# Two-layer mixer with RWKV recurrence, MLA and GQA attention, gated outputs

A Trainium2 kernel in Tile, and a series of changes to it. Each change is traced through the code, then its result is given.

For each of two layers, head normalises xs into the split operands hh and hl, zphase prepares the recurrence inputs in DRAM, rwkv walks twelve chunks, mla and gqa attend, and tail merges the gated branches. Projections are generators: tiles() strings 22 of them together as steps, and pace(n) advances steps n calls at a time so that their matmuls fill gaps in the recurrence. Each of these 22 projections accumulates in PSUM banks of tag "g" (two slots), is evacuated into an "st" tile and is stored to zb_d or g_d; inside gemm_steps it also advances side, which computes modulation parts in the single bank of tag "m". Inside in_line() every matmul gets an ordering edge to the matmul traced before it. tc.issue_after() adds edges behind one given matmul. All other order comes from tracked tile accesses and from slots, which tiles of one tag take in the order in which the code first writes them.

## The inputs

The reference program's inputs, by name, type and shape:

~~~text
x: float32 [1, 512, 1024]
c: float32 [1, 1024]
ctx: float32 [1, 256, 1024]
c_ctx: float32 [1024]
ada_w: float32 [2, 1024, 3072]
ada_b: float32 [2, 3072]
norm_g: float32 [2, 1024]
w_in: float32 [2, 1024, 7584]
a_mu_prev: float32 [2, 1792]
a_mu_next: float32 [2, 1792]
a_w0: float32 [2, 2, 512]
a_w_up: float32 [2, 2, 64, 512]
a_a0: float32 [2, 2, 512]
a_a_up: float32 [2, 2, 64, 512]
a_k_k: float32 [2, 512]
a_k_a: float32 [2, 512]
a_r_k: float32 [2, 8, 64]
a_gn_g: float32 [2, 512]
a_gn_b: float32 [2, 512]
b_q_ln: float32 [2, 256]
b_kv_ln: float32 [2, 128]
b_w_uq: float32 [2, 256, 768]
b_w_ukv: float32 [2, 128, 1024]
b_qn_g: float32 [2, 96]
b_kn_g: float32 [2, 96]
c_qn_g: float32 [2, 64]
c_kn_g: float32 [2, 64]
c_sink: float32 [2, 8]
w_branch_out: float32 [2, 3, 512, 1024]
w_out: float32 [2, 1024, 1024]
~~~

## The kernel

This version passes the check below. Parts that the changes do not touch are left out, as marked.

~~~python
import math
from contextlib import ExitStack, contextmanager
from itertools import chain
import numpy as np
import concourse.bass as bass
import concourse.tile as tile
from concourse import mybir
F32 = mybir.dt.float32
F32R = mybir.dt.float32r
BF16 = mybir.dt.bfloat16
AF = mybir.ActivationFunctionType
ALU = mybir.AluOpType
AX = mybir.AxisListType
PSUM = bass.MemoryType.PSUM
DRAM = bass.MemoryType.DRAM
P = 128
T, NC, NL = 768, 256, 512
CTX, LAT = (0, NC), (NC, NL)
DM, KT = 1024, 8
NT = 60
T_R, T_K, T_V, T_WD, T_AD, T_GA = 0, 4, 8, 12, 13, 14
T_CQ, T_CKV, T_KR, T_GB, T_ZC, T_GC, T_ZG = 18, 20, 21, 22, 26, 32, 36
EPS, GN_EPS, NEG = 1e-6, 64e-5, -1e30
DECAY = math.exp(-0.5)
NCH = 12
GB, RB, CB = 2, 3, 2
FILL = (16, 40, (0, 1, 1))
NS, NG = 4, 3
PC = {}
_o = 0
for _n, _w in (("ada_b", 24), ("norm_g", 8), ("mup", 14), ("mun", 14), ("w0", 8), ("a0", 8), ("kk", 4),
               ("ka", 4), ("rk", 4), ("gng", 4), ("gnb", 4), ("qln", 2), ("kvln", 1)):
    PC[_n] = (_o, _w)
    _o += _w
NPP = _o
FC = {"bq": (0, 96), "bk": (96, 96), "cq": (192, 64), "ck": (256, 64), "sink": (320, 8)}
NFP = 328
CC = {}
# ... lines 39 to 43 left out
NCST = _o
def build(tc, A, out, dbg=None):
    nc = tc.nc
    V, S, G, TE, DMA = nc.vector, nc.scalar, nc.gpsimd, nc.tensor, nc.sync
    WD = nc.scalar
    es = ExitStack()
    cpool = es.enter_context(tc.tile_pool(name="const", bufs=1))
    wpool = es.enter_context(tc.tile_pool(name="wts", bufs=2))
    spool = es.enter_context(tc.tile_pool(name="stage", bufs=2))
    gps = es.enter_context(tc.tile_pool(name="gps", bufs=2, space=PSUM))
    rps = es.enter_context(tc.tile_pool(name="rps", bufs=2, space=PSUM))
    dpool = es.enter_context(tc.tile_pool(name="scr", bufs=1, space=DRAM))
    bands = {}
    @contextmanager
    def band(b):
        keep, mine = tc.cur_priority, bands.get(b, b * 1000000)
        tc.cur_priority = mine
        yield
        bands[b] = tc.cur_priority
        tc.cur_priority = keep
    def mark(label):
        if dbg is not None:
            dbg.append((label, nc.next_id()))
    cst = cpool.tile([P, NCST], F32, name="cst")
    DMA.dma_start(cst, A["cst"])
    C = {n: cst[:, o:o + w] for n, (o, w) in CC.items()}
    ident, bones, ones = C["ident"], C["bones"], C["ones"]
    kbias = cpool.tile([P, 3], F32, name="kbias")
# ... lines 72 to 75 left out
    win = cpool.tile([P, 3, P], BF16, name="win")
# ... lines 77 to 80 left out
    c2 = cpool.tile([P, KT, 2], F32, name="c2")
    DMA.dma_start(c2, A["c2"])
    sc2 = cpool.tile([P, KT, 2], F32, name="sc2")
# ... lines 84 to 86 left out
    sc4 = cpool.tile([P, KT, 4], F32R, name="sc4")
    V.tensor_copy(sc4[:, :, 0:2], sc2)
    V.tensor_tensor(sc4[:, :, 2:4], sc2, sc4[:, :, 0:2].bitcast(F32), ALU.subtract)
    def scr(name, shape):
        return dpool.tile(shape, F32, name=name)
    th_zg = [scr(f"thzg{l}", [24, P, T]) for l in range(2)]
    m_d = [scr(f"md{l}", [8, P, T]) for l in range(2)]
    yg_d = [scr(f"ygd{l}", [12, P, T]) for l in range(2)]
    g_d = [scr(f"gd{l}", [12, P, T]) for l in range(2)]
    zb_d = [scr(f"zbd{l}", [10, P, T]) for l in range(2)]
    x_d = scr("xd", [P, KT, T])
    ar_d = [scr(f"ard{l}", [P, NCH, 2, 8, 64]) for l in range(2)]
    bk_d = [scr(f"bkd{l}", [P, NCH, 8, 2, 64]) for l in range(2)]
    v_d = [scr(f"vd{l}", [64, NCH, 2, 8, 64]) for l in range(2)]
    tt_d = [scr(f"ttd{l}", [P, 8, NCH, 64]) for l in range(2)]
    bv_d = [scr(f"bvd{l}", [4, P, T]) for l in range(2)]
    line = {"on": False, "last": None}
    def queued(i):
        if line["on"] and line["last"] is not None:
            tc.add_manual_dep(i.ins, line["last"].name, mybir.DependencyInfo(
                mybir.DependencyClass.NoSync, mybir.DependencyReason.DATA), reason="line")
        line["last"] = i.ins
    @contextmanager
    def in_line():
        line["on"] = True
        yield
        line["on"] = False
    def mm(o, l, r, start=True, stop=True, **kw):
        queued(TE.matmul(o, l, r, start=start, stop=stop, **kw))
    def transpose(o, i, idn):
        queued(TE.transpose(o, i, idn))
    def split_w(src, shape, tag, bufs=2, pool=wpool, fbufs=4, eng=G, queue=WD):
        w32 = pool.tile(shape, F32, tag=tag + "f", name=tag + "f", bufs=fbufs)
        queue.dma_start(w32.rearrange("p a f -> p (a f)") if len(shape) > len(src.shape) else w32, src)
        wh = pool.tile(shape, F32R, tag=tag + "h", name=tag + "h", bufs=bufs)
        wl = pool.tile(shape, F32R, tag=tag + "l", name=tag + "l", bufs=bufs)
        S.copy(wh, w32)
        eng.tensor_tensor(wl, w32, wh.bitcast(F32), ALU.subtract)
        return wh, wl
    SERVE = -1
    def gemm_steps(src, nk, xh, xl, segs, bank=None, side=iter(())):
        ps = [(rps.tile([P, 512], F32, tag=bank, name="gc", bufs=CB) if bank and n == 512 else
               gps.tile([P, 512], F32, tag="g", name="g", bufs=GB))[:, 0:n] for (s0, n) in segs]
        for k0 in range(0, nk, 4):
            with band(SERVE):
                wh, wl = split_w(src[:, k0:k0 + 4, :], [P, 4, P], "w")
            for k in range(k0, k0 + 4):
                for (s0, n), p in zip(segs, ps):
                    for a, (wt, xt) in enumerate(((wh, xh), (wh, xl), (wl, xh))):
                        mm(p, wt[:, k - k0, :], xt[:, k, s0:s0 + n], start=(k == 0 and a == 0),
                           stop=(k == nk - 1 and a == 2))
                yield
            for _ in zip(range(1 + k0 // 4), side):
                pass
        return ps
    def gemm(*a, **kw):
        g = gemm_steps(*a, **kw)
        while True:
            try:
                next(g)
            except StopIteration as e:
                return e.value
    def ada(l, pp, mod, parts, engs, pool=None):
        o, w = PC["ada_b"]
        opts = dict(pool=pool, fbufs=12, bufs=3, queue=DMA) if pool else {}
        def bank(shape, name):
            if pool:
                return rps.tile(shape, F32, tag="c", name=name, bufs=CB)
            return gps.tile(shape, F32, tag="m", name=name, bufs=1)
        for q in parts:
            ps = bank([4, 512], "modps")
            for k in range(KT):
                with band(SERVE):
                    wh, wl = split_w(A["ada_w"][l, q, k], [P, 4, P], "w", eng=engs[k % len(engs)], **opts)
                    for i, wt in enumerate((wh, wl)):
                        mm(ps, sc4[:, k, :], wt.rearrange("p a f -> p (a f)"), start=(k == 0 and i == 0),
                           stop=(k == KT - 1 and i == 1))
                yield
            row = spool.tile([P, T], F32, tag="st", name="row", bufs=2)[0:4]
            V.tensor_copy(row[:, 0:512], ps)
# ... lines 167 to 171 left out
    def params(l):
        pp = cpool.tile([P, NPP], F32, tag="pp", name="pp", bufs=2)
        DMA.dma_start(pp, A["pp"][l])
        fp = cpool.tile([P, NFP], F32, tag="fp", name="fp", bufs=2)
        DMA.dma_start(fp, A["fp"][l])
        D = {n: pp[:, o:o + w] for n, (o, w) in PC.items()}
        der = cpool.tile([P, 14 + 8 + 8 + 4 + 4], F32, tag="der", name="der", bufs=2)
# ... lines 179 to 186 left out
        F = {n: fp[:, o:o + w] for n, (o, w) in FC.items()}
        return pp, D, F
    def psum_bcast(cols, tag="r"):
        return rps.tile([P, cols], F32, tag=tag, name="pr", bufs=RB)
    def head(l, xs, D, mod, hh, hl, more=iter(())):
        gs = cpool.tile([P, KT, 2], F32, tag="gs", name="gs", bufs=2)
        with tc.tile_pool(name="headp", bufs=2) as hp:
            acc = hp.tile([P, T], F32, name="acc", bufs=1)
            for k in range(KT):
                if k == 0:
                    S.activation(acc, xs[:, k, :], AF.Square)
                else:
                    sq = hp.tile([P, T], F32, tag="sq", name="sq")
                    S.activation(sq, xs[:, k, :], AF.Square)
                    (G if l == 0 else V).tensor_tensor(acc, acc, sq, ALU.add)
            rs = hp.tile([P, T], F32, name="rs", bufs=1)
# ... lines 203 to 207 left out
            for k in range(KT):
# ... lines 209 to 214 left out
                t = hp.tile([P, T], F32, tag="ht", name="ht")
# ... lines 216 to 221 left out
    EV, OD, ALL = slice(0, 64), slice(64, 128), slice(0, P)
    halves = (EV, OD)
    BOTH = (LAT, CTX)
    def nat(ap, d, s0, n, rows=ALL):
        if d == 0:
            return ap[rows, s0:s0 + n]
        return ap[rows, s0 + n - 1:(s0 - 1 if s0 else None):-1]
    def nat3(ap, d, s0, n, rows=ALL):
        return nat(ap, d, s0, n, rows).rearrange("p (c t) -> p c t", t=64)
    def zphase(l, D, hh, hl, last, DL):
        W = A["w_in"][l]
        segs_r = (LAT,) if last else BOTH
        def shifted(j, dst, segs):
            c0, mp, mn = D["c0"][:, j:j + 1], D["mup"][:, j:j + 1], D["mun"][:, j:j + 1]
            for (s0, n), p in zip(segs, gemm(W[j], KT, hh, hl, segs, "c")):
                S.activation(dst[:, s0:s0 + n], p, AF.Copy, scale=c0)
                V.scalar_tensor_tensor(dst[:, s0 + 1:s0 + n], p[:, 0:n - 1], mp, dst[:, s0 + 1:s0 + n],
                                       ALU.mult, ALU.add)
                V.scalar_tensor_tensor(dst[:, s0:s0 + n - 1], p[:, 1:n], mn, dst[:, s0:s0 + n - 1],
                                       ALU.mult, ALU.add)
        with tc.tile_pool(name="zp", bufs=1, reuse_waits="tile") as rp:
            def big(name, shape=None, bufs=1):
                return rp.tile(shape or [P, T], F32, tag=name, name=name, bufs=bufs)
            def tmp():
                return rp.tile([P, T], F32, tag="t3", name="t3", bufs=8)
# ... lines 247 to 264 left out
            for p in range(4):
                def c1(n, j=p):
                    return D[n][:, j:j + 1]
# ... lines 268 to 277 left out
                for d, src in enumerate((vT, vr)):
                    vt = tmp().rearrange("p (b c) -> p b c", c=P)
                    for (s0, n) in BOTH:
                        b0, nb = s0 // P, n // P
                        ps = rps.tile([P, nb, P], F32, tag="r", name="vps", bufs=RB)
# ... lines 283 to 285 left out
                    for h in range(2):
                        for par in range(2):
                            DMA.dma_start(v_d[l][:, h:NCH:2, par, 2 * p + d, :],
                                          vt[64 * h:64 * h + 64, :, 64 * par:64 * par + 64])
                ks = big("ks")
                for d in range(2):
# ... lines 292 to 299 left out
                    V.tensor_tensor_scan(cum, chunk, th, 0.0, ALU.mult, ALU.add)
                    Ep = big("Ep", [P, NCH, 65], 2)
                    G.memset(Ep[:, :, 0:1], 1.0)
                    cum3 = cum.rearrange("p (c t) -> p c t", t=64)
                    S.activation(Ep[:, :, 1:65], cum3, AF.Exp, scale=-DECAY)
                    V.tensor_copy(DL[:, :, 2 * p + d], Ep[:, :, 64])
                    Em = big("Em", [P, NCH, 64])
                    S.activation(Em, cum3, AF.Exp, scale=DECAY)
                    tha = tmp()
# ... lines 309 to 316 left out
                    at, rt = tmp(), tmp()
                    bk = big("bk", [P, NCH, 2, 64])
                    for (s0, n) in BOTH:
                        c, sl = slice(s0 // 64, (s0 + n) // 64), slice(s0, s0 + n)
# ... lines 321 to 331 left out
                    for par, rows in enumerate(halves):
                        DMA.dma_start(ar_d[l][rows, :, par, pd, :], at3[rows])
                        DMA.dma_start(ar_d[l][rows, rc0:NCH, 1 - par, pd, :], rt3[rows, rc0:NCH])
                    DMA.dma_start(bk_d[l][EV, :, pd], bk[EV])
                    for i in range(2):
# ... lines 337 to 356 left out
    def rwkv(l, D, last, DL, B, pace, zlast):
        segs_r = (LAT,) if last else BOTH
        with tc.tile_pool(name="rw", bufs=1, reuse_waits="tile") as rp:
            yo = rp.tile([P, 4, T], F32, name="yo")
            st = {"seen": set(), "S": None}
            parts, YB = {}, {}
            def scores(i):
                if i < NCH:
                    parts[i] = yield from rwkv_scores(l, last, rp, i)
            def invert(g):
                if g < NG:
                    YB[g] = rp.tile([P, 32, 64], F32, tag="YB", name="YB", bufs=2)
                    yield from rwkv_inverse(l, rp, g, YB[g])
            def rest(*gens):
                for g in gens:
                    for _ in g:
                        pass
            with band(B + 1):
                rest(scores(0), scores(1), invert(0))
            with band(B + 4), tc.issue_after(zlast):
                pace(FILL[1])
            with band(B + 1), in_line():
                ahead = iter(())
                for i in range(NCH):
                    if i % NS == 0:
                        rest(ahead)
                        ahead = invert(i // NS + 1)
                    nxt = scores(i + 2)
                    step = rwkv_step(l, last, i, yo, st, DL, rp, parts.pop(i), YB[i // NS])
                    for n in FILL[2]:
                        next(step, None)
                        next(nxt, None)
                        if i % NS == NS - 1:
                            next(ahead, None)
                        pace(n)
                    rest(step, nxt)
                    if i % NS < NS - 1:
                        next(ahead, None)
                mark('rwO'+str(l))
                readout(l, D, rp, yo, segs_r)
    def readout(l, D, rp, yo, segs):
        var = [rp.tile([P, 2, T], F32, tag="AR", name="var", bufs=4) for _ in range(2)]
        for (s0, n) in segs:
            sl = slice(s0, s0 + n)
            for p in range(4):
# ... lines 402 to 405 left out
                sq = rp.tile([P, 512], F32, tag="Rs", name="sq", bufs=1)[:, 0:n]
# ... lines 407 to 415 left out
        for p in range(4):
            for (s0, n) in segs:
                sl = slice(s0, s0 + n)
                ro = rp.tile([P, 2, 512], F32, tag="UV", name="ro", bufs=4)
# ... lines 420 to 427 left out
    def rwkv_scores(l, last, rp, i):
        mark('rwS'+str(l))
        has_r = i >= 4 or not last
        AR = rp.tile([P, 3, 8, 64], F32, tag="AR", name="AR", bufs=4)
        BK = rp.tile([P, 8, 2, 64], F32, tag="BK", name="BK", bufs=3)
        UV = rp.tile([P, 2, 8, 64], F32, tag="UV", name="UV", bufs=4)
# ... lines 434 to 442 left out
        def msk(m, rows):
            a = C[m][rows].unsqueeze(1)
            return a.to_broadcast([a.shape[0], 4, 64])
        TR = rp.tile([P, 8, 2, 64], F32, tag="TR", name="TR", bufs=3)
        BKs = rp.tile([P, 2, 8, 64], F32, tag="BKs", name="BKs", bufs=2)
        for q in range(2):
            pds = slice(4 * q, 4 * q + 4)
            pss = [rps.tile([P, 4, P], F32, tag="r", name="scps", bufs=RB) for _ in range(2)]
# ... lines 451 to 457 left out
            for par, rows in enumerate(halves):
                ps, oth, a0 = pss[par], halves[1 - par], 64 * par
                V.tensor_tensor(AR[oth, 2 * par, pds, :], ps[oth, :, a0:a0 + 64], msk("ms", oth), ALU.mult)
                if has_r:
                    V.tensor_tensor(TR[:, pds, par, :], ps[:, :, 64 - a0:128 - a0], msk("mi", ALL), ALU.mult)
            yield
            mark('rwS'+str(l))
        pss = [rps.tile([P, 8, 64], F32, tag="r", name="bkp", bufs=RB) for _ in range(2)]
        for pd in range(8):
# ... lines 467 to 471 left out
    def rwkv_inverse(l, rp, g, YB):
        mark('rwI'+str(l))
        TT = rp.tile([P, 8, NS, 64], F32, tag="TT", name="TT")
        cs = slice(g * NS, (g + 1) * NS)
# ... lines 476 to 478 left out
        inv = rp.tile([P, 1536], F32, tag="inv", name="inv")
        MB, tmp = inv[:, 0:1024], inv[:, 1024:1536]
        YK = YB[:, :, 32:64]
# ... lines 482 to 488 left out
        for j in range(30, 0, -1):
# ... lines 490 to 494 left out
            if j in (22, 12):
                yield
                mark('rwI'+str(l))
        V.transpose(YB[:, :, 0:32].rearrange("p n j -> p j n"), YK)
        mark('rwL'+str(l))
        V.transpose(MB.rearrange("p (n j) -> p n j", j=32), YB[:, :, 0:32])
        for b0 in (32, 96):
            S.copy(YB[b0:b0 + 32, :, 32:64], YB[b0:b0 + 32, :, 0:32])
        X13 = MB.rearrange("p (n j) -> p n j", j=32)
        yield
        mark('rwL'+str(l))
        for n0 in range(0, 32, 16):
            zp = rps.tile([P, 16, 32], F32, tag="r", name="zp", bufs=RB)
# ... lines 508 to 511 left out
            S.copy(z3, zp)
            yield
            mark('rwL'+str(l))
            yp = rps.tile([P, 16, 32], F32, tag="r", name="yp", bufs=RB)
            for n in range(16):
# ... lines 517 to 522 left out
    def rwkv_step(l, last, i, yo, st, DL, rp, parts, YB):
        mark('rwC'+str(l))
        AR, UV, TR, BKs = parts
        has_r = i >= 4 or not last
        if i == 0:
            for par, rows in enumerate(halves):
                G.memset(UV[rows, par], 0.0)
        else:
            S.copy(UV[EV, 0, :, :], st["S"][EV])
            V.tensor_copy(UV[OD, 1, :, :], st["S"][OD])
        S0 = st["S"]
        Rp = rps.tile([P, 8, 64], F32, tag="c", name="Rp", bufs=CB)
        for pd in range(8):
            for par, rows in enumerate(halves):
                mm(Rp[rows, pd, :], AR[:, 2 * par, pd, :], UV[:, par, pd, :])
        Rs = rp.tile([P, 8, 64], F32, tag="Rs", name="Rs", bufs=1)
        S.copy(Rs, Rp)
        yield
        mark('rwC'+str(l))
        Up = rps.tile([P, 8, 64], F32, tag="c", name="Up", bufs=CB)
        for pd in range(8):
            for rows in halves:
                mm(Up[rows, pd, :], YB[rows, NS * pd + i % NS, :], Rs[rows, pd, :])
        S.copy(UV[EV, 0, :, :], Up[EV])
        V.tensor_copy(UV[OD, 1, :, :], Up[OD])
        yield
        mark('rwC'+str(l))
        So = rp.tile([P, 8, 64], F32, tag="So", name="So", bufs=2)
        if i < NCH - 1:
            Sp = rps.tile([P, 8, 64], F32, tag="c", name="Sp", bufs=CB)
            for pd in range(8):
                for par, rows in enumerate(halves):
                    mm(Sp[rows, pd, :], BKs[:, par, pd, :], UV[:, par, pd, :])
            dl = DL[:, i, :].unsqueeze(2).to_broadcast([P, 8, 64])
            if i > 0:
                V.tensor_tensor(So, S0, Sp, ALU.add)
                V.tensor_tensor(So, So, dl, ALU.mult)
            else:
                V.tensor_tensor(So, Sp, dl, ALU.mult)
        st["S"] = So
        if has_r:
            Yp = rps.tile([P, 8, 64], F32, tag="r", name="Yp", bufs=RB)
            for pd in range(8):
                if i > 0:
                    for par, rows in enumerate(halves):
                        mm(Yp[rows, pd, :], S0[rows, pd, :], AR[rows, 1, pd, :], start=(pd == 0),
                           stop=False, skip_group_check=True)
            for pd in range(8):
                for par, rows in enumerate(halves):
                    mm(Yp[rows, pd, :], UV[:, par, pd, :], TR[:, pd, par, :], start=(i == 0 and pd == 0),
                       stop=True, skip_group_check=True)
            for d in range(2):
                t0 = i * 64 if d == 0 else ((3 - i) * 64 if i < 4 else (15 - i) * 64)
                o_ = yo[:, :, t0:t0 + 64] if d == 0 else yo[:, :, t0 + 63:(t0 - 1 if t0 else None):-1]
                if t0 in st["seen"]:
                    V.tensor_tensor(o_, o_, Yp[:, d:8:2, :], ALU.add)
                else:
                    S.copy(o_, Yp[:, d:8:2, :])
                    st["seen"].add(t0)
    def proj(l, hh, hl, j, dst, segs, kind, side):
        t = spool.tile([P, T], F32, tag="st", name="st", bufs=2)
        ps = yield from gemm_steps(A["w_in"][l][j], KT, hh, hl, segs, None, side)
        with band(SERVE):
            for (s0, n), p in zip(segs, ps):
                sl = slice(s0, s0 + n)
                if kind == "raw":
                    S.copy(t[:, sl], p)
                else:
                    S.activation(t[:, sl], p, AF.Tanh, scale=0.5)
                    if kind == "silu":
                        V.scalar_tensor_tensor(t[:, sl], t[:, sl], 1.0, p, ALU.add, ALU.mult)
            s0 = segs[-1][0]
            DMA.dma_start(dst[:, s0:T], t[:, s0:T])
    def gate_out(l, slot, y, segs):
        for (s0, n) in segs:
            g = spool.tile([P, 512], F32, tag="gt", name="gt", bufs=2)
            DMA.dma_start(g[:, 0:n], g_d[l][slot][:, s0:s0 + n])
            V.scalar_tensor_tensor(g[:, 0:n], g[:, 0:n], 0.5, y[:, s0:s0 + n], ALU.mult, ALU.mult)
            DMA.dma_start(yg_d[l][slot][:, s0:s0 + n], g[:, 0:n])
    def gated(*a):
        gate_out(*a)
        yield
    def bc_h(ap, nh, w):
        return ap.unsqueeze(1).to_broadcast([P, nh, w])
    def rope(ap, x, cos, sin, cols):
        n, w = x.shape[1:]
        t1 = ap.tile([P, cols], F32, tag="rp1", name="rp1", bufs=2)[:, 0:n * w]
        t2 = ap.tile([P, cols], F32, tag="rp2", name="rp2", bufs=2)[:, 0:n * w]
        def halves_of(a):
            return a.rearrange("p n (a b i) -> p n a b i", a=2, b=2)
        V.tensor_tensor(t1.rearrange("p (n f) -> p n f", f=w), x, cos, ALU.mult)
        a2, x5, s5 = (halves_of(a) for a in (t2.rearrange("p (n f) -> p n f", f=w), x, sin))
        for b in range(2):
            V.tensor_tensor(a2[:, :, :, b], x5[:, :, :, 1 - b], s5[:, :, :, b], ALU.mult)
        V.tensor_tensor(x, t1.rearrange("p (n f) -> p n f", f=w), t2.rearrange("p (n f) -> p n f", f=w), ALU.add)
    def rsqrt_small(ap, x, scale):
        S.activation(x, x, AF.Ln, bias=b_eps, scale=scale)
        S.activation(x, x, AF.Exp, scale=-0.5)
# ... lines 621 to 639 left out
    def max_tile(last):
        if last:
            return gps.tile([P, 512], F32, tag="g", name="mps", bufs=GB)
        return rps.tile([P, 512], F32, tag="r", name="mps", bufs=RB)
    def row_max(ps, mx):
        V.tensor_reduce(mx, ps, AX.X, ALU.max)
    def max_rows(mx, r0, nt, row, out, eng):
        rows = slice(r0, r0 + nt)
        ps = rps.tile([P, P], F32, tag="c", name="mxp", bufs=CB)
        mm(ps[rows], mx, ident)
        V.tensor_scalar(row[rows], ps[rows], -1.0, None, ALU.mult)
        eng.tensor_tensor(out.rearrange("p (t q) -> p t q", q=P),
                        row[rows].bitcast(F32).unsqueeze(1).to_broadcast([nt, nt, P]),
                        ident[rows, rows].unsqueeze(2).to_broadcast([nt, nt, P]), ALU.mult)
    def probs(ap, st, n, scale, acc, first, bufs, eng=V):
        hi = ap.tile([P, 512], F32R, tag="ph", name="ph", bufs=bufs)[:, 0:n]
        lo = ap.tile([P, 512], F32R, tag="pl", name="pl", bufs=bufs)[:, 0:n]
        e = acc if first else ap.tile([P, 512], F32, tag="pe", name="pe", bufs=bufs)[:, 0:n]
        S.activation(e, st, AF.Exp, scale=scale)
        S.copy(hi, e)
        eng.tensor_tensor(lo, e, hi.bitcast(F32), ALU.subtract)
        if not first:
            G.tensor_tensor(acc, acc, e, ALU.add)
        return hi, lo
    def normalise(ap, yps, acc, n, y, extra=()):
        h = n // 2
        tb = ap.tile([P, 256], F32, tag="tb", name="tb", bufs=2)[:, 0:h]
# ... lines 667 to 670 left out
        V.tensor_tensor(tb[hi], tb[hi], yps[hi, h:n], ALU.add)
        yield
        sps = rps.tile([P, 256], F32, tag="c", name="sps", bufs=CB)[:, 0:h]
        for a, c0 in ((lo, 0), (hi, h)):
# ... lines 675 to 678 left out
        rec = ap.tile([P, 256], F32, tag="rec", name="rec", bufs=2)[:, 0:h]
# ... lines 680 to 682 left out
    def value_sums(n):
        if n == 512:
            return gps.tile([P, 512], F32, tag="m", name="yps", bufs=1)
        return rps.tile([P, 512], F32, tag="c", name="ypc", bufs=CB)[:, 0:n]
    def mla(l, D, F, last, filler):
# ... lines 688 to 690 left out
        with tc.tile_pool(name="mla", bufs=1, reuse_waits="tile") as ap:
            qt = ap.tile([P, 6 - tq0, 8, 96], F32, name="qt")
            kt = ap.tile([P, 6, 8, 96], F32, name="kt")
            vh = ap.tile([P, 6, 8, 2, 64], F32R, name="vh")
            with tc.tile_pool(name="mlap", bufs=1, reuse_waits="tile") as pp:
                krt = pp.tile([P, 6, 32], F32, name="krt")
                cqh = pp.tile([P, 3, T], F32R, name="cqh")
                cql = pp.tile([P, 3, T], F32R, name="cql")
                rawt = pp.tile([P, 3, T], F32, name="rawt")
                krr = pp.tile([32, T], F32, name="krr")
# ... lines 701 to 704 left out
                ps = rps.tile([P, 6, 32], F32, tag="r", name="krp", bufs=RB)
# ... lines 706 to 712 left out
                rs = pp.tile([P, 2 * T], F32, name="rs")
                for (o, s0, n, j0, nj, g) in srcs:
                    ps = psum_bcast(n)
                    for j in range(nj):
                        sqr = pp.tile([P, 512], F32, tag="sqs", name="sqr", bufs=2)
# ... lines 718 to 730 left out
                skr = pp.tile([P, 6], F32, name="skr")
                sq = pp.tile([P, 512], F32, tag="sqs", name="sqs", bufs=2)
# ... lines 733 to 735 left out
                ss = pp.tile([P, 2, 6, 8], F32, name="ss")
# ... lines 737 to 742 left out
            with tc.tile_pool(name="mlah", bufs=1, reuse_waits="tile") as hp:
                mla_heads(l, last, hp, qt, kt, vh, scale, tq0, filler)
    def mla_project(l, F, ap, g, cqh, cql, krt, skr, qt, kt, vh, ss, tq0):
# ... lines 746 to 748 left out
        for t in range(6):
            ts_ = slice(t * P, (t + 1) * P)
            if t >= tq0:
                ps = rps.tile([P, 384], F32, tag="r", name="qps", bufs=RB)
# ... lines 753 to 757 left out
                sq = ap.tile([P, 512], F32, tag="sqs", name="sqs", bufs=2)
# ... lines 759 to 761 left out
            ps = rps.tile([P, 512], F32, tag="c", name="kvps", bufs=CB)
            for n_, (a, w) in enumerate(((cqh, wkh), (cqh, wkl), (cql, wkh))):
                mm(ps, a[:, 2, ts_], w, start=(n_ == 0), stop=(n_ == 2))
            sq = ap.tile([P, 512], F32, tag="sqs", name="sqs", bufs=2)
# ... lines 766 to 788 left out
    def mla_heads(l, last, ap, qt, kt, vh, scale, tq0, filler):
# ... lines 790 to 793 left out
        khs = [ap.tile([P, T], F32R, name=f"kh{i}") for i in range(2)]
        qhs = [ap.tile([P, T], F32R, name=f"qh{i}") for i in range(2)]
# ... lines 796 to 798 left out
        def prepare(hd):
            kh, qh = khs[hd % 2], qhs[hd % 2]
            kl = ap.tile([96, T], F32R, tag="kl", name="kl", bufs=2)
            ql = ap.tile([96, T], F32R, tag="ql", name="ql", bufs=2)
            for x, xh, xl, t0 in ((kt, kh, kl, 0), (qt, qh, ql, tq0)):
                for ta, tb in ((0, 2), (2, 6)):
                    if ta < t0:
                        continue
                    ps = rps.tile([96, (tb - ta) * P], F32, tag="c", name="trp", bufs=CB)
# ... lines 808 to 811 left out
                    V.tensor_tensor(xl[:, sl], ps, xh[0:96, sl].bitcast(F32), ALU.subtract)
            yield
            mx = ap.tile([P, 2, 6], F32, tag="mx", name="mx", bufs=2)
            for t in range(tq0, 6):
# ... lines 816 to 819 left out
                if t in (3, 5):
                    yield
            V.tensor_tensor(mx[:, 0, 2:6], mx[:, 0, 2:6], mx[:, 1, 2:6], ALU.max)
            row = ap.tile([P, P], F32R, tag="row", name="row", bufs=2)
            max_rows(mx[:, 0, tq0:6], 96, nt, row, qh[xr, tq0 * P:T], G if last else V)
            heads[hd] = kh, kl, qh, ql
        def attend(hd):
            kh, kl, qh, ql = heads[hd]
            par = hd % 2
            if par == 0:
                ys[hd // 2] = ap.tile([P, T], F32, tag="y", name="ymla", bufs=2)
            y = ys[hd // 2]
            acc = ap.tile([P, T], F32, tag="acc", name="acc", bufs=2)
            sums = {}
            def values(k, s0, n, hi, lo, nk):
                if k == 0:
                    sums[s0] = value_sums(n)
                for pt in (hi, lo):
                    mm(sums[s0], vh[:, k, hd].rearrange("p s f -> p (s f)"), pt, start=(k == 0 and pt is hi),
                       stop=(k == nk - 1 and pt is lo))
                if k == nk - 1:
                    later.append(normalise(ap, sums[s0], acc[:, s0:s0 + n], n, y[64 * par:64 * par + 64, s0:s0 + n]))
                    next(later[-1])
            late = []
            for k in range(6):
                ks = slice(k * P, (k + 1) * P)
                for (s0, n) in segs:
# ... lines 847 to 849 left out
                    st = rps.tile([P, 512], F32, tag="r", name="stp", bufs=RB)[:, 0:n]
# ... lines 851 to 854 left out
                    while len(late) > bufs - 2:
                        values(*late.pop(0))
                yield
            for a in late:
                values(*a)
# ... lines 860 to 862 left out
    def gqa(l, D, F, last, filler):
# ... lines 864 to 866 left out
        with tc.tile_pool(name="gqa", bufs=1, reuse_waits="tile") as ap:
            KA = ap.tile([P, 2, T], F32R, name="KA")
            QA = ap.tile([P, 8, T], F32R, name="QA")
            KB = ap.tile([P, 2, 2, T], F32R, name="KB")
            QB = ap.tile([P, 8, T], F32R, name="QB")
            vh = ap.tile([P, 6, 2, 2, 64], F32R, name="vh")
            sink8 = ap.tile([P, 8], F32, name="sink8")
            V.tensor_scalar(sink8, F["sink"], 1.0 / scale, None, ALU.mult)
            with tc.tile_pool(name="gqap", bufs=1, reuse_waits="tile") as pp:
                gqa_prepare(l, F, last, pp, KA, KB, QA, QB, vh, tq0)
            with tc.tile_pool(name="gqah", bufs=1, reuse_waits="tile") as hp:
                gqa_heads(l, F, last, hp, KA, KB, QA, QB, vh, sink8, scale, tq0, filler)
    def gqa_prepare(l, F, last, ap, KA, KB, QA, QB, vh, tq0):
        for kv in range(2):
            S.copy(KA[64:64 + 6 - tq0, kv], ones[64:64 + 6 - tq0, 0:1].to_broadcast([6 - tq0, T]))
        raw = ap.tile([P, 6, T], F32, name="raw")
# ... lines 883 to 885 left out
        qt = ap.tile([P, 6, 8, 64], F32, name="qt")
        kt = ap.tile([P, 6, 2, 64], F32, name="kt")
        ss = ap.tile([P, 6, 10], F32, name="ss")
# ... lines 889 to 891 left out
        for t in range(6):
            ts_ = slice(t * P, (t + 1) * P)
            if t >= tq0:
                ps = rps.tile([P, 512], F32, tag="r", name="qps", bufs=RB)
# ... lines 896 to 898 left out
                sq = ap.tile([P, 512], F32, tag="sqs", name="sqs", bufs=2)
# ... lines 900 to 902 left out
            ps = rps.tile([P, 256], F32, tag="c", name="kps", bufs=CB)
# ... lines 904 to 907 left out
            sq = ap.tile([P, 512], F32, tag="sqs", name="sqs", bufs=2)
# ... lines 909 to 924 left out
        for ta, tb in ((0, 2), (2, 6)):
            sl = slice(ta * P, tb * P)
            ps = rps.tile([P, (tb - ta) * P], F32, tag="r", name="ktp", bufs=RB)
# ... lines 928 to 939 left out
            for pr in range(4):
                ps = rps.tile([P, (tb - ta) * P], F32, tag="r", name="qtp", bufs=RB)
# ... lines 942 to 951 left out
    def gqa_heads(l, F, last, ap, KA, KB, QA, QB, vh, sink8, scale, tq0, filler):
# ... lines 953 to 957 left out
        def prepare(hd):
            kv = hd // 4
            mx = ap.tile([P, 2, 6], F32, tag="mx", name="mx", bufs=2)
            for t in range(tq0, 6):
# ... lines 962 to 971 left out
                if t in (3, 5):
                    yield
            V.tensor_tensor(mx[:, 0, 2:6], mx[:, 0, 2:6], mx[:, 1, 2:6], ALU.max)
            V.tensor_scalar(mx[:, 0, tq0:6], mx[:, 0, tq0:6], sink8[:, hd:hd + 1], None, ALU.max)
            row = ap.tile([P, P], F32R, tag="row", name="row", bufs=2)
            max_rows(mx[:, 0, tq0:6], 64, nt, row, QA[xr, hd, tq0 * P:T], G if last else V)
            er = ap.tile([P, P], F32, tag="er", name="er", bufs=2)
            S.activation(er[xr], row[xr].bitcast(F32), AF.Exp, bias=F["sink"][xr, hd:hd + 1], scale=scale)
            sinks[hd] = er
        def attend(hd):
            kv, par = hd // 4, hd % 2
            if par == 0:
                ys[hd // 2] = ap.tile([P, T], F32, tag="y", name="ygqa", bufs=2)
            y = ys[hd // 2]
            acc = ap.tile([P, T], F32, tag="acc", name="acc", bufs=2)
            sums = {}
            def values(k, g0, s0, n, hi, lo, nk):
                if k == 0:
                    sums[g0] = value_sums(n)
                o = sums[g0][:, s0 - g0:s0 - g0 + n]
                for pt in (hi, lo):
                    mm(o, vh[:, k, kv].rearrange("p s f -> p (s f)"), pt, start=(k == 0 and pt is hi),
                       stop=(k == nk - 1 and pt is lo), skip_group_check=True)
                if k == nk - 1:
                    g1 = NC if g0 == 0 else T
                    later.append(normalise(ap, sums[g0], acc[:, g0:g1], g1 - g0, y[64 * par:64 * par + 64, g0:g1],
                                           share(sinks[hd], g0, g1)))
                    next(later[-1])
            def share(er, g0, g1):
                return [(t * P - g0, ident[xr, xr.start + t - tq0:xr.start + t - tq0 + 1].to_broadcast([nt, 64]), er[xr])
                        for t in range(g0 // P, g1 // P)]
            late = []
            for k in range(6):
                ks = slice(k * P, (k + 1) * P)
                for (g0, n) in segs:
# ... lines 1007 to 1010 left out
                    st = rps.tile([P, 512], F32, tag="r", name="stp", bufs=RB)[:, 0:n]
# ... lines 1012 to 1020 left out
                    while len(late) > bufs - 2:
                        values(*late.pop(0))
                yield
            for a in late:
                values(*a)
# ... lines 1026 to 1028 left out
    def branch(l, n_, tp, segs, bank, put):
        yh = tp.tile([P, 4, T], F32R, tag="yh", name="yh", bufs=1)
        yl = tp.tile([P, 4, T], F32R, tag="yl", name="yl", bufs=1)
        with band(SERVE):
            for j in range(4):
                for (s0, n) in segs:
                    sl = slice(s0, s0 + n)
                    yt = tp.tile([P, 512], F32, tag="ygt", name="ygt", bufs=4)
# ... lines 1037 to 1039 left out
        for j in range(8):
            yield
            ps = gemm(A["w_bo"][l, n_, j], 4, yh, yl, segs, bank)
            with band(SERVE):
                for (s0, n), p_ in zip(segs, ps):
                    th = tp.tile([P, 512], F32, tag="zt", name="zt", bufs=5)[:, 0:n]
                    DMA.dma_start(th, th_zg[l][8 * n_ + j][:, s0:s0 + n])
                    V.scalar_tensor_tensor(th, th, 1.0, p_, ALU.add, ALU.mult)
                    put(j, s0, n, th)
    def early(l, n_, tp, segs):
        def put(j, s0, n, t):
            if n_:
                m0 = tp.tile([P, 512], F32, tag="m0", name="m0", bufs=3)[:, 0:n]
                DMA.dma_start(m0, m_d[l][j][:, s0:s0 + n])
                G.tensor_tensor(t, t, m0, ALU.add)
            DMA.dma_start(m_d[l][j][:, s0:s0 + n], t)
        return branch(l, n_, tp, segs, None, put)
    def tail(l, mod, last, xs):
        segs = (LAT,) if last else (LAT, CTX)
        with tc.tile_pool(name="tailp", bufs=1, reuse_waits="tile") as tp:
            gh = tp.tile([P, 24, 2], F32, name="gh")
            V.tensor_scalar(gh, mod, 0.5, None, ALU.mult)
            mh = tp.tile([P, KT, T], F32R, name="mh")
            ml = tp.tile([P, KT, T], F32R, name="ml")
            def put(j, s0, n, t):
                sl = slice(s0, s0 + n)
                m0 = tp.tile([P, 512], F32, tag="m0", name="m0", bufs=3)[:, 0:n]
                DMA.dma_start(m0, m_d[l][j][:, sl])
                V.tensor_tensor(t, t, m0, ALU.add)
                S.copy(mh[:, j, sl], t)
                V.tensor_tensor(ml[:, j, sl], t, mh[:, j, sl].bitcast(F32), ALU.subtract)
# ... lines 1071 to 1073 left out
            for j in range(8):
                ps = gemm(A["w_out"][l, j], 8, mh, ml, segs, "c")
                for (s0, n), p_ in zip(segs, ps):
                    sl = slice(s0, s0 + n)
                    xo = tp.tile([P, 512], F32, tag="zt", name="xo", bufs=5)
# ... lines 1079 to 1087 left out
    xp = xctx.enter_context(tc.tile_pool(name="xs", bufs=1, side="right"))
    xs = xp.tile([P, KT, T], F32, name="xs")
    actx = ExitStack()
    apool = actx.enter_context(tc.tile_pool(name="ada", bufs=1, side="right", reuse_waits="tile"))
    pars = [params(l) for l in range(2)]
    mods = [cpool.tile([P, 24, 2], F32, name=f"mod{l}") for l in range(2)]
    mark('ada0')
    def first_mods():
        for i, qs in enumerate(((0, 2), (1, 3))):
            for n_, _ in enumerate(ada(0, pars[0][0], mods[0], qs, ((V,), (G, V))[i], apool)):
                if i == 0 and n_ % 2:
                    DMA.dma_start(xs[:, n_ // 2, :], A["xT"][:, n_ // 2, :])
            if i == 0:
                yield
            yield
    more = first_mods()
    next(more)
    side = chain(ada(0, pars[0][0], mods[0], range(4, 6), (G,)), ada(1, pars[1][0], mods[1], range(6), (G,)))
    for l in range(2):
# ... lines 1107 to 1110 left out
        B = 10 * l
        hctx = ExitStack()
        hpool = hctx.enter_context(tc.tile_pool(name="h", bufs=1))
        hh = hpool.tile([P, KT, T], F32R, name="hh")
        hl = hpool.tile([P, KT, T], F32R, name="hl")
        DL = cpool.tile([P, NCH, 8], F32, tag="DL", name="DL")
        def fill(j, dst, sg, kind):
            for _ in proj(l, hh, hl, j, dst, sg, kind, side):
                pass
        with band(B):
            mark(f'head{l}')
            head(l, xs, D, mod, hh, hl, more)
            actx.close()
            xctx.close()
            mark(f'zph{l}')
            zphase(l, D, hh, hl, last, DL)
        def tiles():
            todo = [(T_CQ + j, zb_d[l][j], (LAT,) if last and j < 2 else BOTH, "raw") for j in range(3)]
            todo.append((T_KR, zb_d[l][3], BOTH, "raw"))
            todo += [(T_GA + j, g_d[l][j], segs, "silu") for j in range(4)]
            todo += [(T_GB + j, g_d[l][4 + j], segs, "silu") for j in range(4)]
            todo += [(T_ZC + j, zb_d[l][4 + j], (LAT,) if last and j < 4 else BOTH, "raw") for j in range(6)]
            todo += [(T_GC + j, g_d[l][8 + j], segs, "silu") for j in range(4)]
            for a in todo:
                yield from proj(l, hh, hl, *a, side)
        steps = tiles()
        def pace(n):
            mark(f'gt{l}')
            for _ in zip(range(n), steps):
                pass
        zlast = line["last"]
        with band(B + 4):
            pace(FILL[0])
        rwkv(l, D, last, DL, B, pace, zlast)
        with band(B + 4), tc.issue_after(line["last"]):
            pace(999)
        def gates():
            with band(B + 4):
                for j in range(24):
                    mark(f'zg{l}')
                    fill(T_ZG + j, th_zg[l][j], segs, "tanh")
        bctx = ExitStack()
        def later(n_):
            g = early(l, n_, bp, segs)
            with band(B + 4):
                next(g)
            for _ in range(8):
                yield
                with band(B + 4):
                    mark(f'bo{l}')
                    next(g, None)
                mark(('mla', 'gqa')[n_] + str(l))
        def merge_pool():
            hctx.close()
            return bctx.enter_context(tc.tile_pool(name="bo", bufs=1, reuse_waits="tile"))
# ... lines 1166 to 1170 left out
        with band(B + 3):
            mark(f'mla{l}')
            mla(l, D, F, last, fillers[0])
            mark(f'gqa{l}')
            if last:
                for _ in fillers[0]:
# ... lines 1177 to 1190 left out
        with band(B + 5):
            if not last:
                xctx = ExitStack()
                xp = xctx.enter_context(tc.tile_pool(name="xs", bufs=1, side="right"))
                xs = xp.tile([P, KT, T], F32, name="xs")
            mark(f'tail{l}')
            tail(l, mod, last, xs)
    es.close()
def constants():
    f = np.float32
    cst = np.zeros((P, NCST), f)
    def put(n, a):
        o, w = CC[n]
        cst[:, o:o + w] = a
# ... lines 1205 to 1216 left out
    col = np.tile(np.arange(64), rows).astype(f)
# ... lines 1218 to 1227 left out
def layout(x, c, ctx, c_ctx, ada_w, ada_b, norm_g, w_in, a_mu_prev, a_mu_next, a_w0, a_w_up, a_a0, a_a_up,
# ... lines 1229 to 1231 left out
    def ktiles(w):
        *b, K, Fd = w.shape
        n = len(b)
        w = w.reshape(*b, K // P, P, Fd // P, P)
        return con(w.transpose(*range(n), n + 2, n + 1, n, n + 3))
    def cols(a):
        return a.reshape(a.shape[0], -1, P).transpose(0, 2, 1)
# ... lines 1239 to 1246 left out
    L = 2
# ... lines 1248 to 1261 left out
def kernel(**inputs):
    import concourse.bacc as bacc
    from concourse.bass_utils import run_bass_kernel_spmd
    arrays = layout(**{k: np.asarray(v) for k, v in inputs.items()})
    nc = bacc.Bacc("TRN2", target_bir_lowering=False, num_devices=1)
    A = {n: nc.dram_tensor(n, a.shape, mybir.dt.from_np(a.dtype), kind="ExternalInput").ap() for n, a in arrays.items()}
    out = nc.dram_tensor("out", (P, KT, NL), F32, kind="ExternalOutput").ap()
    with tile.TileContext(nc) as tc:
        build(tc, A, out)
    r = run_bass_kernel_spmd(nc, [arrays], core_ids=[0])
    o = r.results[0]["out"]
    return np.ascontiguousarray(o.transpose(1, 0, 2).reshape(DM, NL).T.reshape(1, NL, DM))
~~~

## The check

Each version is built for the chip and then run in the instruction-level simulator with its race detector on. The run must end, and the outputs must be finite and agree with the reference within bounds. A version can fail by a data race (a PSUM bank conflict among them), a semaphore race, a deadlock, NaN or inf, wrong values, a read of memory that it has not written, or a refusal by the build. The simulator fills memory that was never written with NaN and refuses most reads of bytes that still belong to an earlier tile. Tile gives a tile its slot at its first write; tiles of one tag take their slots in the order in which the code first writes them, while other ready work may be reordered; a deadlock over slots is found when the kernel is built.

## Change 1, to the kernel above

~~~diff
--- before.py
+++ after.py
@@ -24,7 +24,7 @@
 DECAY = math.exp(-0.5)
 NCH = 12
 GB, RB, CB = 2, 3, 2
-FILL = (16, 40, (0, 1, 1))
+FILL = ((32, 40, (2, 2, 2)), (56, 64, (2,2,2)))
 NS, NG = 4, 3
 PC = {}
 _o = 0
@@ -135,7 +135,8 @@
                     for a, (wt, xt) in enumerate(((wh, xh), (wh, xl), (wl, xh))):
                         mm(p, wt[:, k - k0, :], xt[:, k, s0:s0 + n], start=(k == 0 and a == 0),
                            stop=(k == nk - 1 and a == 2))
-                yield
+                if k < nk - 1:
+                    yield
             for _ in zip(range(1 + k0 // 4), side):
                 pass
         return ps
@@ -374,7 +375,7 @@
             with band(B + 1):
                 rest(scores(0), scores(1), invert(0))
             with band(B + 4), tc.issue_after(zlast):
-                pace(FILL[1])
+                pace(FILL[l][1])
             with band(B + 1), in_line():
                 ahead = iter(())
                 for i in range(NCH):
@@ -383,7 +384,7 @@
                         ahead = invert(i // NS + 1)
                     nxt = scores(i + 2)
                     step = rwkv_step(l, last, i, yo, st, DL, rp, parts.pop(i), YB[i // NS])
-                    for n in FILL[2]:
+                    for n in FILL[l][2]:
                         next(step, None)
                         next(nxt, None)
                         if i % NS == NS - 1:
@@ -1131,6 +1132,7 @@
             todo += [(T_GB + j, g_d[l][4 + j], segs, "silu") for j in range(4)]
             todo += [(T_ZC + j, zb_d[l][4 + j], (LAT,) if last and j < 4 else BOTH, "raw") for j in range(6)]
             todo += [(T_GC + j, g_d[l][8 + j], segs, "silu") for j in range(4)]
+            todo += [(T_ZG + j, th_zg[l][j], segs, "tanh") for j in range(24)]
             for a in todo:
                 yield from proj(l, hh, hl, *a, side)
         steps = tiles()
@@ -1140,15 +1142,13 @@
                 pass
         zlast = line["last"]
         with band(B + 4):
-            pace(FILL[0])
+            pace(FILL[l][0])
         rwkv(l, D, last, DL, B, pace, zlast)
         with band(B + 4), tc.issue_after(line["last"]):
-            pace(999)
+            pace(22 * 8 - sum(FILL[l][:2]) - NCH * sum(FILL[l][2]))
         def gates():
             with band(B + 4):
-                for j in range(24):
-                    mark(f'zg{l}')
-                    fill(T_ZG + j, th_zg[l][j], segs, "tanh")
+                pace(999)
         bctx = ExitStack()
         def later(n_):
             g = early(l, n_, bp, segs)
~~~

The change gives each layer its own FILL counts, drops the yield after a projection's last k, and moves the T_ZG projections into steps, which a counted pace and then gates() advance. Two things are to be checked: whether a projection suspended where the counted pace ends can finish before others need its tag "g" slots, and whether all 22 earlier projections are written before mla and gqa read them.

A projection has nk = 8 and now yields for k = 0 to 6. The call after that runs k = 7, the side calls, the evacuation and the next projection's k = 0. Layer 0 makes 32 + 40 + 12 * 6 = 144 calls and the counted pace adds 176 - 72 - 72 = 32, so it stops at 176 = 25 * 7 + 1. Layer 1 makes 56 + 64 + 72 = 192 = 27 * 7 + 3, and its counted pace is range(-16), which is empty.

So todo[25] and todo[27], both T_ZG tiles, stay open. Each owns its "g" banks since k = 0 and needs no more of them. What remains takes weights, hh, hl, an "st" slot and a store to th_zg, which nothing has read. Attention produces none of these, so pace(999) in gates() can finish it.

The entries for zb_d and g_d number 3 + 1 + 4 + 4 + 6 + 4 = 22, the first of todo. Call 22 * 7 + 1 = 155 ends them, within 176 and 192, so their stores are traced before mla and gqa load them. In layer 0 they also make 66 side calls, which end side at its call 65, so no modps keeps tag "m" and no row contests "st".

Verdict: it passes the check.

Result: the version passed the check.

## Change 2, on top of change 1

~~~diff
--- before.py
+++ after.py
@@ -24,7 +24,7 @@
 DECAY = math.exp(-0.5)
 NCH = 12
 GB, RB, CB = 2, 3, 2
-FILL = ((32, 40, (2, 2, 2)), (56, 64, (2,2,2)))
+FILL = ((48, 40, (2, 2, 2)), (72, 64, (2,2,2)))
 NS, NG = 4, 3
 PC = {}
 _o = 0
@@ -1135,6 +1135,7 @@
             todo += [(T_ZG + j, th_zg[l][j], segs, "tanh") for j in range(24)]
             for a in todo:
                 yield from proj(l, hh, hl, *a, side)
+                yield
         steps = tiles()
         def pace(n):
             mark(f'gt{l}')
~~~

The change adds a yield after each projection in tiles() and raises the first FILL count of each layer by 16. Two things are to be checked: whether the paced step counts still complete the first 22 projections before mla and gqa read zb_d and g_d, and whether no projection is left holding tag "g" banks when attention code writes tiles of that tag.

A projection takes eight calls here: seven for k = 0 to 6, and one that runs k = 7, two side calls, the evacuation, the store and the new yield. Call 8m therefore ends exactly m projections. Layer 0 makes 48 + 40 + 12 * 6 = 160 calls and the counted pace adds 176 - 88 - 72 = 16, together 176 = 22 * 8. Layer 1 makes 72 + 64 + 72 = 208 = 26 * 8, with an empty range(-32) after it. The first 22 entries of todo are all that write zb_d and g_d, so every store is traced before `mla(l, D, F, last, fillers[0])`.

At both stops steps rests at the yield in tiles(), after the evacuation has read each bank. The next proj has not been entered, so no "g" bank is waiting for a later call.

Tag "m" is free too. The 22 projections give 66 side calls, and eight parts of eight yields end at call 65, which copies the last modps to row. The 24 or 20 entries left need 192 or 160 calls, inside pace(999).

Verdict: it passes the check.

Result: the version passed the check.

## Change 3, to the kernel above

~~~diff
--- before.py
+++ after.py
@@ -135,7 +135,8 @@
                     for a, (wt, xt) in enumerate(((wh, xh), (wh, xl), (wl, xh))):
                         mm(p, wt[:, k - k0, :], xt[:, k, s0:s0 + n], start=(k == 0 and a == 0),
                            stop=(k == nk - 1 and a == 2))
-                yield
+                if k < nk - 1:
+                    yield
             for _ in zip(range(1 + k0 // 4), side):
                 pass
         return ps
~~~

The change removes the yield after a projection's last k in gemm_steps, so the last matmuls, the side steps and the evacuation fall into one step. Two things are to be checked: whether side still gets enough steps to release modps in tag "m" before value_sums needs it, and whether each projection's evacuation frees its tag "g" banks without waiting on later in_line matmuls.

The side calls stand outside the new condition: `range(1 + k0 // 4)` gives one after k0 = 0 and two after k0 = 4, three per projection. side chains 2 + 6 parts of ada, each yielding once per k; first_mods, which indexes eight columns of xs by `n_ // 2` over two parts, agrees with eight yields a part. That makes 64 yields, and call 65 ends the chain. The 22 projections give 66 calls. `pace(999)` exceeds their 22 * 7 = 154 yields and stands before mla, so the last modps is copied to row before value_sums asks for tag "m".

The order of instructions inside steps is untouched: last matmuls, side, evacuation, next k = 0. Only the cut moves. Two segments take both "g" banks, so the next k = 0 needs the evacuation first.

Inside in_line() the added edge ties a matmul to the matmul traced before it. The evacuation reads matmuls ahead of it in that chain and writes an "st" tile whose slot was held before by an st or a row tile with all its uses traced earlier. Every edge points backward in the code, and no circle forms.

Verdict: it passes the check.

Result: the version passed the check.

## Change 4, to the kernel above

~~~diff
--- before.py
+++ after.py
@@ -1131,8 +1131,10 @@
             todo += [(T_GB + j, g_d[l][4 + j], segs, "silu") for j in range(4)]
             todo += [(T_ZC + j, zb_d[l][4 + j], (LAT,) if last and j < 4 else BOTH, "raw") for j in range(6)]
             todo += [(T_GC + j, g_d[l][8 + j], segs, "silu") for j in range(4)]
+            todo += [(T_ZG + j, th_zg[l][j], segs, "tanh") for j in range(24)]
             for a in todo:
                 yield from proj(l, hh, hl, *a, side)
+                yield
         steps = tiles()
         def pace(n):
             mark(f'gt{l}')
~~~

The change appends the 24 T_ZG projections to todo and adds a yield after each projection, while gates() keeps its own loop over the same tiles. Two things are to be checked: whether both writes of each th_zg[l][j] are ordered before branch loads it and carry the same values, and whether pace(999) exhausts steps while hh and hl are still allocated.

Each th_zg[l][j] is stored by the new todo entry and again by `fill(T_ZG + j, th_zg[l][j], segs, "tanh")`. Both reach proj with the same l, hh, hl, weight `A["w_in"][l][j]`, segments and kind, so the values agree. In the kernel gates() is the only writer of th_zg, and branch loads it, so the call of gates() stands before those loads.

The Trainium skill's page "DMA: Bandwidth & Descriptors" states that two DMAs on one queue are not ordered in their writes and that a wait on the first one's semaphore orders them. th_zg is a tile of dpool, so its accesses are tracked and such waits are generated: the second store follows the first, and the load follows both.

steps holds 22 + 24 = 46 projections of nine calls, 414 in all. Before `pace(999)` there are 16 + 40 + 12 * 2 = 80, so 335 calls exhaust it. That line stands directly after rwkv, ahead of merge_pool and its `hctx.close()`, so hh and hl are allocated. No projection stays open, and side, ended at its call 65, adds no modps to the second pass.

Verdict: it passes the check.

Result: the version passed the check.

## Change 5, on top of change 2

~~~diff
--- before.py
+++ after.py
@@ -1132,10 +1132,8 @@
             todo += [(T_GB + j, g_d[l][4 + j], segs, "silu") for j in range(4)]
             todo += [(T_ZC + j, zb_d[l][4 + j], (LAT,) if last and j < 4 else BOTH, "raw") for j in range(6)]
             todo += [(T_GC + j, g_d[l][8 + j], segs, "silu") for j in range(4)]
-            todo += [(T_ZG + j, th_zg[l][j], segs, "tanh") for j in range(24)]
             for a in todo:
                 yield from proj(l, hh, hl, *a, side)
-                yield
         steps = tiles()
         def pace(n):
             mark(f'gt{l}')
~~~

The change takes the 24 T_ZG projections out of todo and removes the yield after each projection, while gates() still only calls pace(999). Two things are to be checked: whether every th_zg[l][j] that branch loads has been written by some projection, and whether the paced counts complete the 22 remaining projections before mla and gqa read zb_d and g_d.

In the version it starts from, a store to th_zg is made only through the T_ZG line of todo, since proj stores to the dst it is handed. Without that line todo has 3 + 1 + 4 + 4 + 6 + 4 = 22 entries, and every destination is zb_d or g_d. gates() runs only pace(999), which advances steps. fill is still defined, but no printed line calls it. branch still loads `th_zg[l][8 * n_ + j][:, s0:s0 + n]`, memory of dpool that no projection writes.

The other place holds. A projection takes seven calls, and call 22 * 7 + 1 = 155 ends the generator. Layer 0 has made 48 + 40 + 11 * 6 = 154 calls before the twelfth chunk and ends there. Layer 1 starts its chunks at 72 + 64 = 136 and ends in the fourth. zb_d and g_d are complete before mla, and the counted pace and gates() find steps exhausted.

So in layer 0 branch loads a whole 128 by 512 piece of th_zg that is still NaN. On a chip no projection would have written those bytes either.

Verdict: it produces NaN or inf.

Result: the version produced NaN or inf.

~~~text
NonfiniteError: thzg0_96 has 65536 nan elements, 100%
~~~

## Change 6, on top of change 2

~~~diff
--- before.py
+++ after.py
@@ -1135,7 +1135,6 @@
             todo += [(T_ZG + j, th_zg[l][j], segs, "tanh") for j in range(24)]
             for a in todo:
                 yield from proj(l, hh, hl, *a, side)
-                yield
         steps = tiles()
         def pace(n):
             mark(f'gt{l}')
~~~

The change removes the yield after each projection in tiles(), so a projection takes seven steps while the FILL counts and the counted pace stay as they are. Two things are to be checked: whether a projection suspended where the counted pace ends can finish before max_tile or early needs its tag "g" slots, and whether gates() drains steps before hctx.close() frees hh and hl.

A projection yields for k = 0 to 6 and takes seven calls. Layer 0 makes 48 + 40 + 72 + 16 = 176 = 25 * 7 + 1 calls, leaving todo[25] open after k = 0. Layer 1 makes 72 + 64 + 72 = 208 = 29 * 7 + 5, leaving todo[29] open after k = 4. The first 22 entries ended at call 155, so zb_d, g_d and all 65 side calls are done.

The open entry is a T_ZG tile. Its banks were written at k = 0, so it asks for no other "g" slot. Its rest needs weights, hh, hl, an "st" slot that no row contests, and a store to th_zg that no earlier load blocks. None of these waits for attention. In layer 0 max_tile draws from "r"; in layer 1 it can wait for a bank that this projection frees by itself.

steps ends at call 46 * 7 + 1 = 323, so 147 or 115 calls remain, inside pace(999). In the version it starts from, gates() already reads hh and hl for at least 20 T_ZG tiles that branch then loads. Its call therefore stands before `hctx.close()` and before early, and that place is unchanged.

Verdict: it passes the check.

Result: the version passed the check.
